# A change to a kernel

A Trainium2 kernel in Tile. Each change is traced through the code before it is run; then its result is given, and at the end why.

## The inputs

From the reference program:

~~~python
D_MODEL = 1024
BATCH = 1
SEQ = 512
DEPTH = 2
N_A_LAYERS = DEPTH // 2
N_B_LAYERS = DEPTH - N_A_LAYERS
N_DENSE_FFN = (DEPTH + 1) // 2
N_MOE_FFN = DEPTH // 2
S5_GROUP = 16
S5_GROUPS = D_MODEL // S5_GROUP
S5_STATE = 64
S5_DT_MIN = 1e-3
S5_DT_MAX = 1e-1
MLA_HEADS = 8
QK_NOPE = 128
QK_ROPE = 64
V_DIM = 128
Q_LORA = 256
KV_LORA = 128
ROPE_THETA = 10000.0
Q_BLOCK = 128
FFN_DIM = 2816
N_EXPERTS = 8
TOP_K = 2
EXPERT_DIM = 3584
ROUTE_BLOCK = 128
ALPHA = (2.0 * DEPTH) ** 0.25
BETA = (8.0 * DEPTH) ** -0.25
LN_EPS = 1e-5
RMS_EPS = 1e-6
kernel_name = 'yoco_s5_mla_moe_deepnorm'
~~~

The reference program's inputs, by name, type and shape:

~~~text
x: float32 [1, 512, 1024]
s5_lam_re: float32 [1, 64, 64]
s5_lam_im: float32 [1, 64, 64]
s5_log_step: float32 [1, 64]
s5_b_re: float32 [1, 64, 64, 16]
s5_b_im: float32 [1, 64, 64, 16]
s5_c_re: float32 [1, 64, 16, 64]
s5_c_im: float32 [1, 64, 16, 64]
s5_d: float32 [1, 1024]
s5_w_glu: float32 [1, 1024, 2048]
mla_q_w_a: float32 [1, 1024, 256]
mla_q_norm: float32 [1, 256]
mla_q_w_b: float32 [1, 256, 1536]
mla_o_w: float32 [1, 1024, 1024]
kv_w_a: float32 [1024, 192]
kv_norm: float32 [128]
kv_w_b: float32 [128, 2048]
ffn_w_in: float32 [1, 1024, 5632]
ffn_w_out: float32 [1, 2816, 1024]
moe_router: float32 [1, 1024, 8]
moe_w_in: float32 [1, 8, 1024, 7168]
moe_w_out: float32 [1, 8, 3584, 1024]
ln_g: float32 [2, 2, 1024]
ln_b: float32 [2, 2, 1024]
~~~

## The kernel

This version passes the check below. Parts that the changes do not touch are left out, as marked.

~~~python
import math
from contextlib import ExitStack
import concourse.bass as bass
import concourse.tile as tile
from concourse import mybir
F = mybir.dt.float32
R = mybir.dt.float32r
H = mybir.dt.float16
I32 = mybir.dt.int32
AF = mybir.ActivationFunctionType
OP = mybir.AluOpType
AX = mybir.AxisListType
D = 1024
KD = 8
SEQ = 512
TT = 4
G, NP, GC = 64, 64, 16
# ... lines 18 to 21 left out
HEADS = 8
NE = 8
ED = 3584
CH = 256
NCH = ED // CH
CAPS = (168, 152, 144, 136, 132, 128, 124, 120)
PLAN = ((4,), (0, 7), (1, 6), (2,), (3,), (5,))
DUE = ((0, 7), (1, 6), (2, 3), (), (5,), ())
RANKS = [r for ph in PLAN for r in ph]
LAST = RANKS[-1]
BASES = {r: sum(CAPS[q] for q in RANKS[:i]) for i, r in enumerate(RANKS)} | {LAST: 0}
SLOTS = sum(CAPS) - CAPS[LAST]
MOE = [(r, c) for ph in PLAN for c in range(NCH) for r in ph]
ALPHA = math.sqrt(2.0)
NEG = -1.0e30
WS = 1024.0
XS = 16.0
HS = 16.0
LNS = 608
# ... lines 41 to 49 left out
class Stream:
# ... lines 51 to 63 left out
    def convert(self, upto, alloc=None, eng=None, scale=None):
        nc = self.k.nc
        eng = eng or nc.vector
# ... lines 67 to 92 left out
class Kernel:
# ... lines 94 to 108 left out
    def consts(self):
# ... lines 110 to 112 left out
        nc.gpsimd.iota(jp, pattern=[[1, 128]], base=0, channel_multiplier=-1)
        self.ident = p.tile([128, 128], F, name="ident")
        nc.vector.tensor_scalar(self.ident, jp, 0.0, None, op0=OP.is_equal)
        self.identr = p.tile([128, 128], R, name="identr")
        nc.vector.tensor_scalar(self.identr, jp, 0.0, None, op0=OP.is_equal)
        self.identh = p.tile([128, 128], H, name="identh")
        nc.vector.tensor_scalar(self.identh, jp, 0.0, None, op0=OP.is_equal)
        self.maskr = p.tile([128, 128], R, name="maskr")
        nc.vector.tensor_scalar(self.maskr, jp, 0.0, NEG, op0=OP.is_gt, op1=OP.mult)
        self.before = p.tile([128, 128], H, name="before")
        nc.vector.tensor_scalar(self.before, jp, 0.0, None, op0=OP.is_gt)
        self.ones = p.tile([128, 128], H, name="ones")
        nc.vector.memset(self.ones, 1.0)
        self.sm = self.pool("small", "left")
    def small(self, shape, name, dtype=F, bufs=4):
        return self.sm.tile(shape, dtype, name=name, tag=name, bufs=bufs)
    def rsqrt(self, vs, mul, add):
        V = self.nc.vector
        n = vs[0].shape[1]
        w = [(v, *(self.small([128, 4], "rs_" + c)[:, :n] for c in "hyt")) for v in vs]
        for v, h, y, t in w:
            V.tensor_scalar(h, v, -0.5 * mul, -0.5 * add, op0=OP.mult, op1=OP.add)
        for v, h, y, t in w:
            V.tensor_scalar(y.bitcast(I32), h.bitcast(I32), -0.5, RSQRT, op0=OP.mult, op1=OP.add)
        for _ in range(3):
# ... lines 138 to 148 left out
    def load_gb(self, layer, which, eng=None):
        g = self.gbp.tile([128, 2, D], F, name="gb", tag="gb", bufs=1)
        for i, n in enumerate(("ln_g", "ln_b")):
            src = self.A[n][layer, which]
            (eng or self.nc.gpsimd).dma_start(g[:, i], bass.AP(tensor=src.tensor, offset=src.offset, ap=[[0, 128], [1, D]]))
        self.gb = g
        self.junk = self.gbp.tile([128, D], mybir.dt.bfloat16, name="junk", tag="junk", bufs=1)
    def ln(self, x, sums):
        m = self.ln_sq(x, sums)
        yield
        self.ln_norm([m])
        yield
        self.ln_gb(x)
        yield
    def ln_sq(self, x, sums):
        nc = self.nc
        V = nc.vector
        nm = self.small([128, 1], "ln_nm")
        if sums.shape[1] == 2:
            V.tensor_scalar(nm, sums[:, 0:1], sums[:, 1:2], -1.0 / D, op0=OP.add, op1=OP.mult)
        else:
            V.tensor_reduce(nm, sums, axis=AX.X, op=OP.add)
            V.tensor_scalar(nm, nm, -1.0 / D, None, op0=OP.mult)
        ss = self.small([128, 1], "ln_ss")
        nc.scalar.activation(self.junk, x, AF.Square, bias=nm, accum_out=ss)
        return x, nm, ss
    def ln_norm(self, ms):
        nc = self.nc
        rs = self.rsqrt([ss for _, _, ss in ms], 1.0 / D, 1e-5)
        nbs = [self.small([128, 1], "ln_nb") for _ in ms]
        for (x, nm, ss), r, nb in zip(ms, rs, nbs):
            nc.vector.tensor_mul(nb, nm, r)
        for (x, nm, ss), r, nb in zip(ms, rs, nbs):
# ... lines 182 to 189 stand in the diff
        return self.ps.tile([128, 512], F, name=name, tag="ps", bufs=8)
    def transpose_tt(self, src, tt):
        nc = self.nc
        for hf in range(2):
            p = self.bank()
            for i in range(4):
                k = hf * 4 + i
                nc.tensor.transpose(p[:, i * 128:(i + 1) * 128], src[:, k * 128:(k + 1) * 128], self.ident)
            pv = p.rearrange("p (k t) -> p k t", k=4)
            hi = self.xh[:, hf * 4:hf * 4 + 4, tt * 128:(tt + 1) * 128]
            nc.scalar.activation(hi, pv, AF.Copy)
            nc.vector.tensor_sub(self.xl[:, hf * 4:hf * 4 + 4, tt * 128:(tt + 1) * 128], pv, hi.bitcast(F))
    def warm(self, n):
        p = self.bank("warm").rearrange("p (a b) -> p a b", a=4)
        for _ in range(n):
            self.nc.tensor.matmul(p, self.identr, self.identr[:, None].to_broadcast([128, 4, 128]), start=True, stop=True)
    def mm3(self, out, lh, ll, rh, rl, first, last, **kw):
        mm = self.nc.tensor.matmul
        mm(out, lh, rh, start=first, stop=False, **kw)
        mm(out, lh, rl, start=False, stop=False, **kw)
        mm(out, ll, rh, start=False, stop=last, **kw)
# ... lines 211 to 215 left out
    def glu_mms(self, acc, tt, kp, w):
        ts = slice(tt * 128, (tt + 1) * 128)
        for j in range(2):
            k = 2 * kp + j
            o = k % 4 * 512
            self.mm3(acc, self.xh[:, k, ts], self.xl[:, k, ts], w[0][:, o:o + 512], w[1][:, o:o + 512], k == 0, k == KD - 1)
    def glu_quarter(self, q, st, before=None):
        acc = [self.bank("glu") for _ in range(TT)]
        for kp in range(4):
# ... lines 225 to 228 left out
            for tt in range(TT):
                self.glu_mms(acc[tt], tt, kp, w)
                if kp == 3:
                    self.glu_evac(q, tt, acc[tt])
    def glu_last(self, st):
        ws = [st.out.pop(i) for i in (6, 7)]
        ln = []
        for tt in range(TT):
            acc = self.bank("glu")
# ... lines 238 to 240 left out
            for kp in range(4):
                self.glu_mms(acc, tt, kp, ws[kp // 2])
            if tt in (1, 2):
                next(ln[tt - 1])
            if tt >= 2:
                self.transpose_tt(self.X[:, tt - 2], tt - 2)
            if tt == 3:
                next(ln[2])
            self.glu_evac(3, tt, acc)
            ln.append(self.ln(self.X[:, tt], self.lsum[:, tt]))
            next(ln[tt])
            if tt < 2:
                next(ln[tt])
        next(ln[2])
        next(ln[3])
        next(ln[3])
        return [st.out.pop(self.c_ffn + i) for i in range(2)]
    def glu_evac(self, q, tt, acc):
# ... lines 259 to 263 left out
        nc.vector.scalar_tensor_tensor(x, x, ALPHA, sg, op0=OP.mult, op1=OP.add, accum_out=self.lsum[:, tt, q:q + 1])
# ... lines 265 to 284 left out
    def ffn_f(self, f, w, t0, t1):
# ... lines 286 to 299 left out
        hh, hl = (h[:, f % 2, t0:t1] for h in self.h[f // 2])
        nc.scalar.activation(hh, sg, AF.Copy)
        nc.vector.tensor_sub(hl, sg, hh.bitcast(F))
    def slot(self, name, dtype=R, low=False):
        shape = [128, 4096 if dtype == H else 2048]
        if low:
            return self.sl.tile(shape, dtype, name=name, tag="s8", bufs=2)
        return self.sp.tile(shape, dtype, name=name, tag="s8", bufs=9)
    def pair(self):
        return self.slot("wh"), self.slot("wl")
    def ffn_out(self, st):
        nchunk = NF // 2
        acc = [[self.bank() for _ in range(2)] for _ in range(TT)]
# ... lines 313 to 319 left out
        for tt in range(TT):
# ... lines 321 to 329 left out
    def residual(self, tt, acc):
        sums = self.small([128, 2], "res_s")
        for hf in range(2):
            x = self.X[:, tt, hf * 512:(hf + 1) * 512]
            self.nc.vector.scalar_tensor_tensor(x, x, ALPHA, acc[hf], op0=OP.mult, op1=OP.add,
                                                accum_out=sums[:, hf:hf + 1])
# ... lines 336 to 367 left out
        self.ch, self.cl = view(self.slot("ch")), view(self.slot("cl"))
# ... lines 369 to 371 left out
    def mla_a(self, tt, wa):
# ... lines 373 to 384 left out
        ss = self.small([128, 2], "ss")
# ... lines 386 to 410 left out
    def mla_rope_q(self, tt, w):
# ... lines 412 to 419 left out
        q4, t2 = (r[:, i * 512:(i + 1) * 512].rearrange("p (h v n) -> p h v n", h=HEADS, v=2) for i in range(2))
# ... lines 421 to 435 left out
        for hf in range(2):
# ... lines 437 to 445 left out
        for tt in range(TT):
# ... lines 447 to 523 left out
    def mla(self, st):
        nc = self.nc
        c0 = self.c_mla
        X = self.X
        ln = []
        for tt, acc in enumerate(self.ffn_out(st)):
# ... lines 530 to 595 left out
        for h in range(HEADS + 1):
            if h == HEADS:
                wq = wk = qk = self.qa = self.ch = self.cl = None
            for qb in range(TT):
                if h:
                    low = self.mla_pt(qb)
# ... lines 602 to 628 left out
        self.lg = None
        for tt in range(TT):
# ... lines 631 to 635 left out
            acc = [self.bank() for _ in range(2)]
            for c in range(4):
                self.out_mms(acc, (self.xh[:, 2 * c:2 * c + 2], self.xl[:, 2 * c:2 * c + 2]), tt, wo[c], c == 0, c == 3)
            ln = self.residual(tt, acc)
            next(ln)
# ... lines 641 to 651 left out
        self.dump("x3", X)
    def route_setup(self):
        nc = self.nc
        self.wr = self.mp.tile([128, KD, NE], F, name="wr")
        nc.sync.dma_start(self.wr, self.A["moe_router"][0].rearrange("(k p) e -> p k e", p=128))
        self.xfh, self.xfl = (self.slot(n, H, low=True).rearrange("p (t d) -> p t d", t=TT) for n in ("xfh", "xfl"))
        self.x3t = self.slot("x3t", F).rearrange("p (b k t) -> p b k t", b=2, k=KD)
    def route_t(self, tt):
        nc = self.nc
        x = self.X[:, tt]
        xt = self.x3t[:, tt % 2]
        for hf in range(2):
            p = self.bank()
            for i in range(4):
                k = hf * 4 + i
                nc.tensor.transpose(p[:, i * 128:(i + 1) * 128], x[:, k * 128:(k + 1) * 128], self.ident)
            pv = p.rearrange("p (k t) -> p k t", k=4)
            if hf:
                nc.scalar.activation(xt[:, 4:8], pv, AF.Copy)
            else:
                nc.vector.tensor_copy(xt[:, 0:4], pv)
    def route_l(self, tt):
        nc = self.nc
        if self.lg is None:
            self.lg = self.bank("lg")
        lg = self.lg
        xt = self.x3t[:, tt % 2]
        for k in range(KD):
            nc.tensor.matmul(lg[:, tt * NE:(tt + 1) * NE], xt[:, k], self.wr[:, k], start=k == 0, stop=k == KD - 1)
    def route_x(self, tt):
        nc = self.nc
        x = self.X[:, tt]
        nc.scalar.activation(self.xfh[:, tt], x, AF.Copy, scale=XS)
        nc.vector.scalar_tensor_tensor(self.xfl[:, tt], x, XS, self.xfh[:, tt], op0=OP.mult, op1=OP.subtract)
    def route(self, lg):
        nc = self.nc
        p = self.rp
        V = nc.vector
        bc = lambda a, s: a.to_broadcast(s)
        self.iof = p.tile([128, 256], F, name="iof")
        nc.gpsimd.iota(self.iof, pattern=[[1, 256]], base=0, channel_multiplier=0,
                       allow_small_or_imprecise_dtypes=True)
        self.capb = p.tile([128, 2, NE], F, name="capb")
        for r in range(NE):
            V.memset(self.capb[:, 0, r:r + 1], float(CAPS[r]))
            V.memset(self.capb[:, 1, r:r + 1], float(BASES[r]))
        s3 = [128, TT, NE]
        def t3(name):
            return p.tile(s3, F, name=name)
        def t2(name, n=TT):
            return p.tile([128, n], F, name=name)
        ev = self.iof[:, :NE]
        em = p.tile([128, NE], F, name="em")
        V.tensor_scalar(em, ev, -64.0, None, op0=OP.add)
# ... lines 706 to 744 stand in the diff
        V.tensor_reduce(rk, gt, axis=AX.X, op=OP.add)
        rh = p.tile(s88, F, name="rh")
        V.tensor_tensor(rh, bc(rk[:, None, :], s88), bc(ev[:, :, None], s88), op=OP.is_equal)
        tmp = p.tile(s88, F, name="tmp88")
        V.tensor_mul(tmp, rh, bc(ev[:, None, :], s88))
        ordf = t2("ordf", NE)
        V.tensor_reduce(ordf, tmp, axis=AX.X, op=OP.add)
# ... lines 752 to 766 stand in the diff
            cr = t2("cr", NE)
            V.tensor_reduce(cr, tmp2, axis=AX.X, op=OP.add)
# ... lines 769 to 780 stand in the diff
            nc.scalar.activation(e, d, AF.Exp)
            g = [t2("g0"), t2("g1")]
# ... lines 783 to 788 stand in the diff
            rf = t2("rf")
            own = t2("own")
            rl = bc(rh[:, LAST, None, :], s3)
            for i in range(2):
                V.tensor_mul(t, oh[i], rl)
                V.tensor_reduce(own, t, axis=AX.X, op=OP.add)
                V.tensor_scalar(own, own, -1.0, 1.0, op0=OP.mult, op1=OP.add)
                gi = t2(f"gi{i}")
                V.tensor_mul(gi, g[i], own)
                self.gate.append(gi)
# ... lines 799 to 804 stand in the diff
            self.G = t3("Gd")
            V.tensor_mul(self.G, oh[0], bc(g[0][:, :, None], s3))
# ... lines 807 to 815 stand in the diff
        sel = self.hp.tile([128, TT, max(CAPS)], H, name="sel", tag="sel", bufs=2)
# ... lines 817 to 822 stand in the diff
        n = min(512 // cap, 4)
        for part, x in enumerate((self.xfh, self.xfl)):
            for k0 in range(0, KD, n):
                k1 = min(k0 + n, KD)
                p = self.gbank()
                for k in range(k0, k1):
                    for tt in range(TT):
                        nc.tensor.matmul(p[:, (k - k0) * cap:(k - k0 + 1) * cap], x[:, tt, k * 128:(k + 1) * 128],
                                         sel[:, tt, :cap], start=tt == 0, stop=tt == TT - 1)
                pv = p[:, :(k1 - k0) * cap].rearrange("p (k s) -> p k s", s=cap)
                if share and (part + k0 // n) % 2:
                    nc.vector.tensor_copy(t[:, part, k0:k1], pv)
                else:
                    nc.scalar.activation(t[:, part, k0:k1], pv, AF.Copy)
                if k1 == KD and part:
# ... lines 838 to 848 stand in the diff
    def moe_load(self, upto):
        nc = self.nc
        wi = self.A["moe_w_in"][0].rearrange("e (k p) (v f) -> p e k v f", p=128, v=2)
        wo = self.A["moe_w_out"][0].rearrange("e (f p) d -> p e f d", p=128)
        while self.nload < min(upto, 3 * NE * NCH):
            i, part = divmod(self.nload, 3)
            r, c = MOE[i]
            e = self.ereg[r]
            t = self.big.tile([128, 2048], F, name="mraw", tag="r8", bufs=6)
            if part < 2:
                nc.sync.dma_start(t.rearrange("p (k f) -> p k f", k=KD),
                                  wi[:, bass.ds(e, 1), :, part, c * CH:(c + 1) * CH].rearrange("p o k f -> p (o k) f"))
            else:
                nc.sync.dma_start(t.rearrange("p (f d) -> p f d", d=D),
                                  wo[:, bass.ds(e, 1), 2 * c:2 * c + 2].rearrange("p o f d -> p (o f) d"))
            self.mraw[i, part] = t
            self.nload += 1
    def moe_conv(self, i, part):
        nc = self.nc
        if i >= NE * NCH:
            return
        raw = self.mraw.pop((i, part))
        if part == 0:
            w = self.wp.tile([128, 2, 2, KD * CH], H, name="wi", tag="wf", bufs=2)
            w = [w[:, 0], w[:, 1]]
            w += [self.op.tile([128, 2 * D], H, name=n, tag=n, bufs=3) for n in ("woh", "wol")]
            self.mw[i] = w
        wih, wil, woh, wol = self.mw[i]
        hi, lo = (wih[:, part], wil[:, part]) if part < 2 else (woh, wol)
        nc.scalar.activation(hi, raw, AF.Copy, scale=WS)
        self.mlo.append((3 * i + part, lo, raw, hi))
    def moe_lo(self):
        if self.mlo:
            n, lo, raw, hi = self.mlo.pop(0)
            self.nc.vector.scalar_tensor_tensor(lo, raw, WS, hi, op0=OP.mult, op1=OP.subtract)
            self.moe_load(n + 7)
    def moe_in(self, i, ft):
        nc = self.nc
        r, c = MOE[i]
        cap = CAPS[r]
        wih, wil = self.mw[i][:2]
        xh, xl = self.xe[r]
        p = self.gbank()
        for v in range(2):
            for k in range(KD):
                s = slice(k * CH + ft * 128, k * CH + (ft + 1) * 128)
                self.mm3(p[:, v * cap:(v + 1) * cap], wih[:, v, s], wil[:, v, s], xh[:, k], xl[:, k],
                         k == 0, k == KD - 1)
        sg = self.hp.tile([128, max(CAPS)], F, name="hs", tag="hs", bufs=3)[:, :cap]
        h = self.hp.tile([128, max(CAPS)], F, name="hf", tag="hf", bufs=3)[:, :cap]
        nc.scalar.activation(sg, p[:, :cap], AF.Silu, scale=1.0 / (WS * XS))
        nc.vector.scalar_tensor_tensor(h, p[:, cap:2 * cap], HS / (WS * XS), sg, op0=OP.mult, op1=OP.mult)
        hh = self.hp.tile([128, max(CAPS)], H, name="hh", tag="hh", bufs=5)[:, :cap]
        hl = self.hp.tile([128, max(CAPS)], H, name="hl", tag="hl", bufs=5)[:, :cap]
        nc.vector.tensor_copy(hh, h)
        nc.vector.tensor_sub(hl, h, hh)
        self.mh[i, ft] = (hh, hl)
    def moe_out(self, i):
        r, c = MOE[i]
        cap = CAPS[r]
        woh, wol = self.mw.pop(i)[2:]
        direct = cap <= 128
        if c == 0:
            n = 2 if direct else 3
            self.y[r] = self.py.tile([128, n, 512], F, name=f"y{n}", tag=f"y{n}", bufs=1)
        y = self.y[r]
        for ft in range(2):
            hh, hl = self.mh.pop((i, ft))
            first, last = c == 0 and ft == 0, c == NCH - 1 and ft == 1
            if direct:
                for hf in range(2):
                    s = slice(ft * D + hf * 512, ft * D + (hf + 1) * 512)
                    self.mm3(y[:cap, hf], hh, hl, woh[:, s], wol[:, s], first, last)
                continue
            for dt in range(KD):
                b, o = divmod(dt, 3)
                s = slice(ft * D + dt * 128, ft * D + (dt + 1) * 128)
                self.mm3(y[:, b, o * cap:(o + 1) * cap], woh[:, s], wol[:, s], hh, hl, first and o == 0, last,
                         skip_group_check=True)
    def moe_y(self, r):
        nc = self.nc
        cap = CAPS[r]
        y = self.y.pop(r)
        if cap <= 128:
            yr = self.hp.tile([128, D], F, name="yr", tag="yr", bufs=2)
            for hf in range(2):
                nc.scalar.activation(yr[:cap, hf * 512:(hf + 1) * 512], y[:cap, hf], AF.Copy, scale=1.0 / (WS * HS))
            nc.gpsimd.dma_start(self.Y[BASES[r]:BASES[r] + cap], yr[:cap])
            return
        ys = self.hp.tile([128, 3, 512], F, name="ys", tag="ys", bufs=1)
        for b in range(3):
            n = (2 if b == 2 else 3) * cap
            nc.scalar.activation(ys[:, b, :n], y[:, b, :n], AF.Copy, scale=1.0 / (WS * HS))
        self.ys[r] = ys
    def moe_rows(self, r):
        nc = self.nc
        cap = CAPS[r]
        ys = self.ys.pop(r)
        for s0 in range(0, cap, 128):
            n = min(128, cap - s0)
            yr = self.hp.tile([128, D], F, name="yr", tag="yr", bufs=2)
            for hf in range(2):
                p = self.gbank()
                for i in range(4):
                    b, o = divmod(hf * 4 + i, 3)
                    nc.tensor.transpose(p[:n, i * 128:(i + 1) * 128], ys[:, b, o * cap + s0:o * cap + s0 + n], self.ident)
                nc.scalar.activation(yr[:n, hf * 512:(hf + 1) * 512], p[:n], AF.Copy)
                if hf:
                    row = BASES[r] + s0
                    nc.gpsimd.dma_start(self.Y[row:row + n], yr[:n])
# ... lines 959 to 986 stand in the diff
        self.mraw, self.mw, self.mh, self.ys, self.mlo, self.y = {}, {}, {}, {}, [], {}
        self.nload = 0
        self.moe_load(6)
        for r in PLAN[0]:
            for _ in self.dispatch(r, True):
                pass
        for part in range(3):
            self.moe_conv(0, part)
            self.moe_lo()
        self.moe_conv(1, 0)
# ... lines 997 to 1013 stand in the diff
                    work[p].pop(0)
                    done[p] -= 1
# ... lines 1016 to 1023 stand in the diff
                self.moe_in(i, 0)
                self.moe_conv(i + 1, 2)
                self.moe_lo()
                fill(i)
                self.moe_in(i, 1)
                self.moe_conv(i + 2, 0)
                self.moe_lo()
                if MOE[i][1] == NCH - 1:
                    del self.xe[MOE[i][0]]
            if i < tot:
                fill(i)
            if i > 0:
                self.moe_out(i - 1)
                r, c = MOE[i - 1]
                if c == NCH - 1 and r != LAST:
                    self.moe_y(r)
                    if r in self.ys:
                        rows.append(self.moe_rows(r))
        for w in work:
            for g in w:
                list(g)
    def finish(self):
        nc = self.nc
# ... lines 1047 to 1092 stand in the diff
    def general(self, flag):
        nc, tc = self.nc, self.tc
        V = nc.vector
        reg = nc.values_load(flag[0:1, 0:1], min_val=0, max_val=1,
                             skip_runtime_bounds_check_because="the result of a comparison")
        with tc.If(reg > 0):
            p = self.pool("general", "right")
            ps = self.pool("general_ps", None, space=bass.MemoryType.PSUM)
            xt = p.tile([128, KD, 512], F, name="gxt")
            acc = p.tile([128, TT, D], F, name="gacc")
            for tt in range(TT):
                for k in range(KD):
                    b = ps.tile([128, 512], F, name="gp", tag="gp", bufs=6)
                    nc.tensor.transpose(b[:, :128], self.X[:, tt, k * 128:(k + 1) * 128], self.ident)
                    V.tensor_copy(xt[:, k, tt * 128:(tt + 1) * 128], b[:, :128])
                V.tensor_scalar(acc[:, tt], self.X[:, tt], ALPHA, None, op0=OP.mult)
            for e in range(NE):
                wi = self.A["moe_w_in"][0, e].rearrange("(k p) (v f) -> p k v f", p=128, v=2)
                wo = self.A["moe_w_out"][0, e].rearrange("(f p) d -> p f d", p=128)
                with tc.For_i(0, ED // 128, 1) as f:
                    w = p.tile([128, KD, 2, 128], F, name="gw", tag="gw", bufs=1)
                    for v in range(2):
                        nc.sync.dma_start(w[:, :, v], wi[:, :, v, bass.ds(f * 128, 128)])
                    w2 = p.tile([128, D], F, name="gw2", tag="gw2", bufs=1)
                    nc.sync.dma_start(w2, wo[:, bass.ds(f, 1)].rearrange("p o d -> p (o d)"))
                    b = [ps.tile([128, 512], F, name="gp", tag="gp", bufs=6) for _ in range(2)]
                    for v in range(2):
                        for k in range(KD):
                            nc.tensor.matmul(b[v], w[:, k, v], xt[:, k], start=k == 0, stop=k == KD - 1)
# ... lines 1122 to 1124 left out
                    for tt in range(TT):
                        for hf in range(2):
                            y = ps.tile([128, 512], F, name="gp", tag="gp", bufs=6)
                            nc.tensor.matmul(y, h[:, tt * 128:(tt + 1) * 128], w2[:, hf * 512:(hf + 1) * 512],
                                             start=True, stop=True)
                            a = acc[:, tt, hf * 512:(hf + 1) * 512]
                            V.scalar_tensor_tensor(a, y, self.G[:, tt, e:e + 1], a, op0=OP.mult, op1=OP.add)
            for tt in range(TT):
                sums = self.small([128, 1], "fin_s")
                V.tensor_reduce(sums, acc[:, tt], axis=AX.X, op=OP.add)
                list(self.ln(acc[:, tt], sums))
                nc.sync.dma_start(self.out[0, tt * 128:(tt + 1) * 128], acc[:, tt])
            ps.release()
            p.release()
    def s5_loads(self):
        nc = self.nc
        A = self.A
# ... lines 1142 to 1151 left out
        for i, n in enumerate(("s5_b_re", "s5_b_im")):
# ... lines 1153 to 1157 left out
        for i, n in enumerate(("s5_c_re", "s5_c_im")):
            src = A[n][0].rearrange("g c p -> (g c) p").rearrange("(k q) p -> q k p", q=128)
            for r in range(2):
                nc.sync.dma_start(self.cin[:, i, :, r], src)
# ... lines 1162 to 1168 left out
    def s5_tile(self, name, shape=(128, 32), dtype=F):
        return self.r2.tile(list(shape), dtype, name="s5_" + name)
    def s5_params(self):
        nc = self.nc
        V = nc.vector
        T = self.s5_tile
# ... lines 1175 to 1177 left out
        ps = self.bank()
# ... lines 1179 to 1209 left out
        nc.scalar.activation(sh, th, AF.Sin, scale=0.5)
# ... lines 1211 to 1218 left out
        m1 = T("m1")
# ... lines 1220 to 1286 left out
    def cmul(self, eng, dst, x, cf, g0, g1, conj=False):
# ... lines 1288 to 1303 left out
        return bass.AP(tensor=x.tensor, offset=x.offset + x.ap[1][0], ap=[x.ap[0], [-x.ap[1][0], 2]] + list(x.ap[2:]))
# ... lines 1305 to 1323 left out
    def s5_a(self, eng, h):
        A = self.wp.tile([128, 2, 16, L * GC], F, name="s5_A", tag="wf", bufs=2)
        at = lambda t0, t1: A[:, :, :, t0 * GC:t1 * GC]
# ... lines 1327 to 1333 left out
    def s5_in(self, h, A, E):
        nc = self.nc
        V = nc.vector
        S = self.S
        V.memset(S[:, :, h * 16:h * 16 + 16, 0:1], 0.0)
        def trans(b, hh):
            p = self.bank()
            at = self.r3.tile([128, 2, 2, 128], F, name="s5_at", tag="s5_at", bufs=2)
# ... lines 1342 to 1348 left out
        for b in range(4):
            q = self.bank()
            for hh in range(2):
                at = nxt
                if 2 * b + hh < 7:
                    nxt = trans(b + hh, 1 - hh)
                for i in range(2):
                    g = (h * 16 + b * 4 + hh * 2 + i) * 2
                    for part in range(2):
                        o = ((hh * 2 + i) * 2 + part) * 64
                        for par in range(2):
                            rows = slice(par * 64, par * 64 + 64)
# ... lines 1361 to 1366 left out
        V = self.nc.vector
# ... lines 1368 to 1372 left out
        for part in range(2):
# ... lines 1374 to 1376 left out
        V = self.nc.vector
        hs = slice(h * 16, h * 16 + 16)
        dec = self.dec[:, hs].rearrange("p g j -> p (g j)")
        for part in range(2):
# ... lines 1381 to 1385 left out
    def s5_c(self):
        nc = self.nc
        for part in range(2):
            for hf in range(2):
# ... lines 1390 to 1394 left out
                for par in range(2):
                    rows = slice(par * 64, par * 64 + 64)
                    nc.scalar.activation(self.O[rows, part, hf * 16:hf * 16 + 16, 0:GC], pv[rows, :, par], AF.Copy,
                                         scale=-1.0 if part else 1.0)
# ... lines 1399 to 1403 left out
    def s5_dd(self):
        V = self.nc.vector
# ... lines 1406 to 1410 left out
        ps = self.bank()
# ... lines 1412 to 1418 left out
    def s5_bz(self, h):
        hs = slice(h * 16, h * 16 + 16)
        for par in range(2):
            rows = slice(par * 64, par * 64 + 64)
# ... lines 1423 to 1427 left out
    def s5_k(self, h):
        nc = self.nc
        mm = nc.tensor.matmul
        T = self.T[h]
        K = self.big.tile([128, 2, 4, 128], F, name="s5_K", tag="r8", bufs=6)
        for v in range(2):
            b = self.bank()
            for k in range(4):
# ... lines 1436 to 1439 left out
                own, late = ([[self.bz[:, part * 1024 + pr * 64 + sh:part * 1024 + pr * 64 + sh + 64]
# ... lines 1441 to 1456 left out
    def s5_y(self, dp):
# ... lines 1458 to 1460 left out
        T = self.T[dp // 2]
        halves = [slice(par * 64, par * 64 + 64) for par in range(2)]
        for i in range(2):
            dt = 2 * dp + i
            p = self.bank()
            for q in range(4):
                pr = dt * 4 + q
# ... lines 1468 to 1480 left out
            x.t[h] = self.big.tile([128, 4, 512], R, name=n, tag="r8", bufs=6)
# ... lines 1482 to 1493 left out
    def run(self):
# ... lines 1495 to 1498 left out
        self.Y = dram.tile([SLOTS, D], F, name="Y")
        psA = self.ps = self.pool("psA", None, space=bass.MemoryType.PSUM)
        self.wp = self.pool("w", "right")
        self.big = self.pool("big", "left")
        if phases != "moe":
# ... lines 1504 to 1556 left out
            self.X = self.pool("x", "left").tile([128, TT, D], F, name="X")
            nc.sync.dma_start(self.X, self.A["x"][0].rearrange("(t p) d -> p t d", p=128))
            self.gbp = self.pool("gb", "left")
            self.tp = self.pool("glu_t", "left")
            self.lsum = self.small([128, TT, 4], "lsum", bufs=1)
# ... lines 1562 to 1577 left out
            def ahead(kp):
                if kp == 2:
                    st.load(10, lambda: self.slot("raw", F))
# ... lines 1581 to 1584 left out
            self.dump("x1", self.X)
# ... lines 1586 to 1590 left out
        else:
            self.X = self.pool("x", "left").tile([128, TT, D], F, name="X")
            self.gbp = self.pool("gb", "left")
            self.mp = self.pool("mla", "left")
            self.sl = self.pool("s8_low", "right")
            self.sp = self.pool("s8", "right")
            nc.gpsimd.dma_start(self.X, self.A["x3"].rearrange("(t p) d -> p t d", p=128))
            self.route_setup()
            self.lg = None
            for tt in range(TT):
                self.route_t(tt)
                self.route_l(tt)
                self.route_x(tt)
            self.x3t = None
            self.sp.release()
# ... lines 1606 to 1616 stand in the diff
        self.py = self.pool("psY", None, space=bass.MemoryType.PSUM)
        self.xep = self.pool("xe", "left")
        self.xe = {}
# ... lines 1620 to 1626 stand in the diff
        self.xep.release()
        self.py.release()
        self.pg.release()
        self.general(flag)
        self.close()
def body(tc, A, out, dev=None):
    with tc.manual_schedule():
        Kernel(tc, A, out, dev).run()
_INS = ['x', 's5_lam_re', 's5_lam_im', 's5_log_step', 's5_b_re', 's5_b_im', 's5_c_re', 's5_c_im',
        's5_d', 's5_w_glu', 'mla_q_w_a', 'mla_q_norm', 'mla_q_w_b', 'mla_o_w', 'kv_w_a', 'kv_norm', 'kv_w_b',
        'ffn_w_in', 'ffn_w_out', 'moe_router', 'moe_w_in', 'moe_w_out', 'ln_g', 'ln_b']
_OUTS = [((1, 512, 1024), 'float32')]
def rope_table():
# ... lines 1640 to 1642 left out
    return np.stack([np.cos(ang), -np.sin(ang), np.sin(ang)], axis=1).astype(np.float32)
def kernel(**inputs):
# ... lines 1645 to 1650 left out
    aps = {n: nc.dram_tensor(f"in_{n}_dram", a.shape, mybir.dt.from_np(a.dtype), kind="ExternalInput").ap()
           for n, a in arrays.items()}
    outs = [nc.dram_tensor(f"out_{i}_dram", s, mybir.dt.from_np(_np.dtype(d)), kind="ExternalOutput").ap()
            for i, (s, d) in enumerate(_OUTS)]
# ... lines 1655 to 1658 left out
~~~

## The check

Each version is built for the chip and then run in the instruction-level simulator with its race detector on. The run must end, and the outputs must be finite and agree with the reference within bounds. A version can fail by a data race, a semaphore race, a deadlock, NaN or inf, wrong values, a read of memory that it has not written, or a refusal by the build. The simulator fills memory that was never written with NaN and refuses most reads of bytes that still belong to an earlier tile. Tile gives a tile its slot at its first write; tiles of one tag take their slots in the order in which the code first writes them, while other ready work may be reordered; a deadlock over slots is found when the kernel is built. The race detector takes semaphore waits and drains, with what follows from them, as order. Queue order serves between TensorE's matmuls and transposes, except in the row-tile case below; on another engine it does not order a compute instruction's write after an earlier compute instruction's read, whatever the distance. It also counts as data races, when nothing orders them, two engines on one PSUM bank and 32-partition quadrant, reads included; two matmuls from different row tiles of one tiling mode into one bank and quadrant; and two Pool instructions in which different Q7 cores both read or both write the same 16 partitions, the cores being counted from each operand's start partition. A wait on an engine's compute instruction covers its earlier compute instructions. Most reads of SBUF or PSUM bytes last written under another tensor's name are refused, padding included.

## Change 1, to the kernel above

~~~diff
--- before.py
+++ after.py
@@ -182,8 +182,8 @@
             nc.scalar.activation(x, x, AF.Identity, scale=r, bias=nb)
     def ln_gb(self, x, cut=LNS):
         nc = self.nc
-        g, b = self.gb[:, 0], self.gb[:, 1]
-        for eng, c in ((nc.vector, slice(0, cut)), (nc.gpsimd, slice(cut, D))):
+        g, b = self.gb[:x.shape[0], 0], self.gb[:x.shape[0], 1]
+        for eng, c in ((nc.vector, slice(0, cut)), (nc.gpsimd, slice(cut, D)))[cut == 0:]:
             eng.tensor_mul(x[:, c], x[:, c], g[:, c])
             eng.tensor_add(x[:, c], x[:, c], b[:, c])
     def bank(self, name="ps"):
@@ -706,39 +706,27 @@
         emb = bc(em[:, None, :], s3)
         lt = t3("lt")
         V.tensor_copy(lt, lg[:, :TT * NE].rearrange("p (t e) -> p t e", t=TT))
-        m, oh = [], []
-        cur = lt
-        for i in range(2):
-            mi = t2(f"m{i}")
-            V.tensor_reduce(mi, cur, axis=AX.X, op=OP.max)
-            eq = t3(f"eq{i}")
-            V.tensor_tensor(eq, cur, bc(mi[:, :, None], s3), op=OP.is_equal)
-            V.tensor_mul(eq, eq, emb)
-            ix = t2(f"ix{i}")
-            V.tensor_reduce(ix, eq, axis=AX.X, op=OP.min)
-            o = t3(f"oh{i}")
-            V.tensor_tensor(o, emb, bc(ix[:, :, None], s3), op=OP.is_equal)
-            m.append(mi)
-            oh.append(o)
-            if i == 0:
-                cur = t3("l2")
-                V.scalar_tensor_tensor(cur, o, -3.0e38, lt, op0=OP.mult, op1=OP.add)
+        m0, m1, l2 = t2("f0"), t2("f1"), t3("l2")
         M = p.tile(s3, H, name="M")
-        V.tensor_add(M, oh[0], oh[1])
+        V.tensor_reduce(m0, lt, axis=AX.X, op=OP.max)
+        V.tensor_tensor(l2, lt, bc(m0[:, :, None], s3), op=OP.is_equal)
+        V.scalar_tensor_tensor(l2, l2, -3.0e38, lt, op0=OP.mult, op1=OP.add)
+        V.tensor_reduce(m1, l2, axis=AX.X, op=OP.max)
+        V.tensor_tensor(M, lt, bc(m1[:, :, None], s3), op=OP.is_ge)
         mc = p.tile([128, TT + 1, NE], H, name="mc")
-        V.memset(mc[:, 0], 0.0)
-        for tt in range(TT):
-            V.tensor_add(mc[:, tt + 1], mc[:, tt], M[:, tt])
+        with nc.allow_low_precision("small integers"):
+            V.tensor_reduce(mc[:, TT], M.rearrange("p t e -> p e t"), axis=AX.X, op=OP.add)
         pc = self.bank()
         nc.tensor.matmul(pc[:, 0:NE], self.ones, mc[:, TT], start=True, stop=True)
+        V.memset(mc[:, 0], 0.0)
+        for tt in range(TT - 1):
+            V.tensor_add(mc[:, tt + 1], mc[:, tt], M[:, tt])
         pp = self.bank()
         nc.tensor.matmul(pp[:, :TT * NE], self.before, M.rearrange("p t e -> p (t e)"), start=True, stop=False)
         nc.tensor.matmul(pp[:, :TT * NE], self.ones, mc[:, 0:TT].rearrange("p t e -> p (t e)"), start=False, stop=True)
         s88 = [128, NE, NE]
-        cnt = t2("cnt", NE)
-        V.tensor_copy(cnt, pc[:, :NE])
         key = t2("key", NE)
-        V.scalar_tensor_tensor(key, cnt, 8.0, ev, op0=OP.mult, op1=OP.subtract)
+        V.scalar_tensor_tensor(key, pc[:, :NE], 8.0, ev, op0=OP.mult, op1=OP.subtract)
         gt = p.tile(s88, F, name="gt")
         V.tensor_tensor(gt, bc(key[:, None, :], s88), bc(key[:, :, None], s88), op=OP.is_gt)
         rk = t2("rk", NE)
@@ -752,15 +740,17 @@
         self.order = p.tile([128, NE], I32, name="order")
         V.tensor_copy(self.order, ordf)
         pm = t3("pm")
+        V.scalar_tensor_tensor(pm, pp[:, :TT * NE].rearrange("p (t e) -> p t e", t=TT), 1.0, M, op0=OP.add, op1=OP.mult)
+        self.pr = p.tile([128, TT, NE], F, name="pr")
+        s4 = [128, TT, NE, NE]
+        t4 = p.tile(s4, F, name="t4")
+        V.tensor_mul(t4, bc(rh[:, None], s4), bc(pm[:, :, None, :], s4))
+        V.tensor_reduce(self.pr, t4, axis=AX.X, op=OP.add)
+        cnt = t2("cnt", NE)
         pos = t3("pos")
-        V.tensor_copy(pos, pp[:, :TT * NE].rearrange("p (t e) -> p t e", t=TT))
-        V.scalar_tensor_tensor(pm, pos, 1.0, M, op0=OP.add, op1=OP.mult)
-        self.pr = p.tile([128, TT, NE], F, name="pr")
-        s4 = [128, NE, NE]
-        for tt in range(TT):
-            t4 = p.tile(s4, F, name="t4", tag="t4", bufs=2)
-            V.tensor_mul(t4, rh, bc(pm[:, tt, None, :], s4))
-            V.tensor_reduce(self.pr[:, tt], t4, axis=AX.X, op=OP.add)
+        def keep():
+            V.tensor_copy(cnt, pc[:, :NE])
+            V.tensor_copy(pos, pp[:, :TT * NE].rearrange("p (t e) -> p t e", t=TT))
         def late():
             tmp2 = p.tile(s88, F, name="tmp88b")
             V.tensor_mul(tmp2, rh, bc(cnt[:, None, :], s88))
@@ -769,12 +759,44 @@
             V.tensor_tensor(cr, cr, self.capb[:, 0], op=OP.is_gt)
             self.over = t2("over", 1)
             V.tensor_reduce(self.over, cr, axis=AX.X, op=OP.add)
+            two = t2("two", 1)
+            V.tensor_reduce(two, mc[:, TT], axis=AX.X, op=OP.add)
+            V.tensor_scalar(two, two, float(2 * TT), None, op0=OP.is_gt)
+            V.tensor_add(self.over, self.over, two)
+            cl = t2("cl", 1)
+            V.tensor_reduce(cl, tmp2[:, LAST], axis=AX.X, op=OP.add)
+            V.tensor_scalar(two, cl, 1.0, None, op0=OP.is_lt)
+            V.tensor_add(self.over, self.over, two)
+            self.empty = p.tile([128, CAPS[LAST]], H, name="empty")
+            V.tensor_scalar(self.empty, self.iof[:, :CAPS[LAST]], cl, None, op0=OP.is_ge)
+            self.first = t2("first")
+            V.tensor_scalar(self.first, self.pr[:, :, LAST], 1.0, None, op0=OP.is_equal)
+            yield
+            m, oh = [], []
+            cur = lt
+            for i in range(2):
+                mi = t2(f"m{i}")
+                V.tensor_reduce(mi, cur, axis=AX.X, op=OP.max)
+                eq = t3(f"eq{i}")
+                V.tensor_tensor(eq, cur, bc(mi[:, :, None], s3), op=OP.is_equal)
+                V.tensor_mul(eq, eq, emb)
+                ix = t2(f"ix{i}")
+                V.tensor_reduce(ix, eq, axis=AX.X, op=OP.min)
+                o = t3(f"oh{i}")
+                V.tensor_tensor(o, emb, bc(ix[:, :, None], s3), op=OP.is_equal)
+                m.append(mi)
+                oh.append(o)
+                yield
+                if i == 0:
+                    cur = t3("lb")
+                    V.scalar_tensor_tensor(cur, o, -3.0e38, lt, op0=OP.mult, op1=OP.add)
             V.tensor_mul(tmp2, rh, bc(self.capb[:, 1, :, None], s88))
             be = t2("be", NE)
             V.tensor_reduce(be, tmp2.rearrange("p r e -> p e r"), axis=AX.X, op=OP.add)
             row = t3("row")
             V.tensor_tensor(row, pos, bc(be[:, None, :], s3), op=OP.add)
             V.tensor_scalar(row, row, float(SLOTS - 1), None, op0=OP.min)
+            yield
             d = t2("gd")
             V.tensor_sub(d, m[1], m[0])
             e = t2("ge")
@@ -783,6 +805,7 @@
             V.tensor_scalar(g[1], e, 1.0, None, op0=OP.add)
             V.reciprocal(g[0], g[1])
             V.tensor_mul(g[1], e, g[0])
+            yield
             self.gate = []
             self.rows = []
             t = t3("trow")
@@ -799,6 +822,7 @@
                 V.tensor_mul(t, oh[i], row)
                 V.tensor_reduce(rf, t, axis=AX.X, op=OP.add)
                 V.tensor_mul(rf, rf, own)
+                yield
                 ri = p.tile([128, TT], I32, name=f"ri{i}")
                 V.tensor_copy(ri, rf)
                 self.rows.append(ri)
@@ -807,9 +831,12 @@
             V.tensor_mul(t, oh[1], bc(g[1][:, :, None], s3))
             V.tensor_add(self.G, self.G, t)
             V.tensor_mul(t, self.G, rl)
-            self.glast = t2("glast")
-            V.tensor_reduce(self.glast, t, axis=AX.X, op=OP.add)
-        return late
+            self.aux = p.tile([128, TT, 2], F, name="aux")
+            nc.gpsimd.iota(self.aux[:, :, 0], pattern=[[128, TT]], base=0, channel_multiplier=1,
+                           allow_small_or_imprecise_dtypes=True)
+            V.tensor_reduce(self.aux[:, :, 1], t, axis=AX.X, op=OP.add)
+            yield
+        return keep, late
     def dispatch(self, r, share=False):
         nc = self.nc
         cap = CAPS[r]
@@ -817,6 +844,9 @@
         for tt in range(TT):
             nc.vector.tensor_scalar(sel[:, tt, :cap], self.iof[:, 1:cap + 1], self.pr[:, tt, r:r + 1], None,
                                     op0=OP.is_equal)
+            if r == LAST:
+                nc.vector.scalar_tensor_tensor(sel[:, tt, :cap], self.empty, self.first[:, tt:tt + 1], sel[:, tt, :cap],
+                                               op0=OP.mult, op1=OP.add)
         yield
         t = self.xep.tile([128, 2 * KD * max(CAPS)], H, name="xe", tag="xe", bufs=4)[:, :2 * KD * cap]
         t = t.rearrange("p (a k s) -> p a k s", a=2, k=KD)
@@ -838,11 +868,8 @@
                     self.xe[r] = (t[:, 0], t[:, 1])
                 yield
         if r == LAST:
-            p = self.gbank()
-            for tt in range(TT):
-                nc.tensor.matmul(p[:cap, tt * 128:(tt + 1) * 128], sel[:, tt, :cap], self.identh, start=True, stop=True)
-            self.selt = self.hp.tile([128, 512], R, name="selt")
-            nc.scalar.activation(self.selt[:cap], p[:cap], AF.Copy)
+            self.sel32 = self.hp.tile([128, TT, cap], F, name="sel32")
+            nc.scalar.activation(self.sel32, sel[:, :, :cap], AF.Copy)
             yield
     def gbank(self):
         return self.pg.tile([128, 512], F, name="gu", tag="gu", bufs=3)
@@ -959,28 +986,64 @@
                 yield
     def moe_sum(self):
         nc = self.nc
-        self.acc = [self.slot("acc", F, low=True).rearrange("p (t d) -> p t d", t=2) for _ in range(2)]
-        self.acc = [a[:, t] for a in self.acc for t in range(2)]
+        V = nc.vector
+        cap = CAPS[LAST]
+        acc = [self.slot("acc", F, low=True).rearrange("p (t d) -> p t d", t=2) for _ in range(2)]
+        acc = [a[:, t] for a in acc for t in range(2)]
         for tt in range(TT):
-            nc.gpsimd.tensor_scalar(self.acc[tt], self.X[:, tt], ALPHA, None, op0=OP.mult)
+            nc.gpsimd.tensor_scalar(acc[tt], self.X[:, tt], ALPHA, None, op0=OP.mult)
+        yield
+        todo = [(tt, i) for tt in range(TT) for i in range(2)]
+        yg = []
+        room = [self.xep.tile([128, KD * max(CAPS)], F, name="yg", tag="xe", bufs=4)[:, :D] for _ in range(3)]
+        room += [self.hp.tile([128, D], F, name="yr", tag="yr", bufs=2) for _ in range(2)]
+        def gather():
+            if todo:
+                y = room[-len(todo) % 5]
+                tt, i = todo.pop(0)
+                nc.gpsimd.indirect_dma_start(out=y, out_offset=None, in_=self.Y,
+                                             in_offset=bass.IndirectOffsetOnAxis(ap=self.rows[i][:, tt:tt + 1], axis=0))
+                yg.append(y)
+        def end(tt):
+            self.ln_gb(acc[tt], 0)
+            nc.gpsimd.dma_start(self.out[0, tt * 128:(tt + 1) * 128], acc[tt])
+        for _ in range(5):
+            gather()
+        for _ in range(3):
             yield
-        yg = []
-        def add():
-            tt, i, y = yg.pop(0)
-            nc.vector.scalar_tensor_tensor(self.acc[tt], y, self.gate[i][:, tt:tt + 1], self.acc[tt], op0=OP.mult,
-                                           op1=OP.add)
+        va = self.py.tile([128, 3, 512], F, name="va", tag="y3", bufs=1)
+        m = self.sums = []
         for tt in range(TT):
             for i in range(2):
-                if len(yg) == 2:
-                    add()
-                    yield
-                y = self.hp.tile([128, D], F, name="yr", tag="yr", bufs=2)
-                nc.gpsimd.indirect_dma_start(out=y, out_offset=None, in_=self.Y,
-                                             in_offset=bass.IndirectOffsetOnAxis(ap=self.rows[i][:, tt:tt + 1], axis=0))
-                yg.append((tt, i, y))
-        for _ in range(2):
+                yield
+                sums = self.small([128, 1], "fin_s")
+                V.scalar_tensor_tensor(acc[tt], yg.pop(0), self.gate[i][:, tt:tt + 1], acc[tt], op0=OP.mult, op1=OP.add,
+                                       accum_out=sums)
+                gather()
+            m.append(self.ln_sq(acc[tt], sums))
+            if tt == 3:
+                end(1)
             yield
-            add()
+            for b in range(3):
+                n = 2 if b == 2 else 512
+                src = self.aux[:, tt] if b == 2 else acc[tt][:, b * 512:(b + 1) * 512]
+                nc.tensor.matmul(va[:cap, b, :n], self.sel32[:, tt], src, start=tt == 0, stop=tt == TT - 1)
+            if tt == 2:
+                end(0)
+            if tt % 2:
+                yield
+                self.ln_norm(m[tt - 1:tt + 1])
+        yield
+        self.va = room[0]
+        for b in range(2):
+            nc.scalar.activation(self.va[:cap, b * 512:(b + 1) * 512], va[:cap, b], AF.Copy)
+        self.tok = self.hp.tile([128, 1], I32, name="tok")
+        V.tensor_copy(self.tok[:cap], va[:cap, 2, 0:1])
+        self.gs = self.hp.tile([128, 1], F, name="gs")
+        V.tensor_scalar(self.gs[:cap], va[:cap, 2, 1:2], 1.0 / (WS * HS), None, op0=OP.mult)
+        for tt in (2, 3):
+            yield
+            end(tt)
         yield
     def moe(self, late):
         tot = len(MOE)
@@ -997,17 +1060,22 @@
         work = [[g for r in due for g in [self.dispatch(r)]] for due in DUE]
         work[-1].append(self.moe_sum())
         pieces = [sum(1 + 2 * -(-KD // min(512 // CAPS[r], 4)) + (r == LAST) for r in due) for due in DUE]
-        pieces[-1] = 13
+        pieces[-1] = 22
         phase = [p for p, ph in enumerate(PLAN) for _ in range(NCH * len(ph))]
         steps = [2 * (NCH * len(ph) - 1) for ph in PLAN]
         done = [0] * len(PLAN)
         at = [0] * len(PLAN)
         rows = []
         def fill(i):
-            if rows and next(rows[0], True) is True:
-                rows.pop(0)
             p = phase[min(i, tot - 1)]
+            for _ in range(1 + (p == len(PLAN) - 1)):
+                if rows and next(rows[0], True) is True:
+                    rows.pop(0)
             at[p] += 1
+            if p == len(PLAN) - 1 and done[p] and (rows or i == phase.index(p)):
+                steps[p] -= 1
+                at[p] -= 1
+                return
             while work[p] and done[p] * steps[p] < pieces[p] * at[p]:
                 done[p] += 1
                 if next(work[p][0], True) is True:
@@ -1016,8 +1084,8 @@
             if p == len(DUE) - 2 and not any(work[:-1]):
                 self.xfh = self.xfl = None
         for i in range(tot + 1):
-            if i == 2 * NCH:
-                late()
+            if i == NCH:
+                rows.append(late())
             if i < tot:
                 self.moe_conv(i + 1, 1)
                 self.moe_lo()
@@ -1047,46 +1115,32 @@
         V = nc.vector
         p = self.hp
         cap = CAPS[LAST]
-        bad = p.tile([128, TT + 1], H, name="bad")
-        V.tensor_copy(bad[:, TT:], self.over)
+        bad = p.tile([128, TT + 2], H, name="bad")
+        V.memset(bad, 0.0)
+        def check(i, ss):
+            ok = self.small([128, 1], "ok")[:ss.shape[0]]
+            V.tensor_scalar(ok, ss, 3.0e38, None, op0=OP.is_lt)
+            V.tensor_scalar(bad[:ss.shape[0], i:i + 1], ok, -1.0, 1.0, op0=OP.mult, op1=OP.add)
+        V.tensor_copy(bad[:, TT + 1:], self.over)
+        for tt in range(TT):
+            check(tt, self.sums[tt][2])
         y = self.y.pop(LAST)
-        yh, yl = (p.tile([128, D], R, name=n, tag="yr", bufs=2).rearrange("p (v d) -> p v d", v=2) for n in ("yh", "yl"))
+        v = self.va[:cap]
+        sums = self.small([128, 2], "res_s")[:cap]
         for hf in range(2):
-            nc.scalar.activation(yh[:cap, hf], y[:cap, hf], AF.Copy, scale=1.0 / (WS * HS))
-            V.scalar_tensor_tensor(yl[:cap, hf], y[:cap, hf], 1.0 / (WS * HS), yh[:cap, hf].bitcast(F), op0=OP.mult,
-                                   op1=OP.subtract)
-        m = []
-        def add(tt):
-            sums = self.small([128, 2], "res_s")
-            for hf in range(2):
-                b = self.gbank()
-                for i, part in enumerate((yh, yl)):
-                    nc.tensor.matmul(b, self.selt[:cap, tt * 128:(tt + 1) * 128], part[:cap, hf], start=i == 0, stop=i == 1)
-                a = self.acc[tt][:, hf * 512:(hf + 1) * 512]
-                V.scalar_tensor_tensor(a, b, self.glast[:, tt:tt + 1], a, op0=OP.mult, op1=OP.add,
-                                       accum_out=sums[:, hf:hf + 1])
-            m.append(self.ln_sq(self.acc[tt], sums))
-        def end(tt, cut):
-            self.ln_gb(self.acc[tt], cut)
-            nc.sync.dma_start(self.out[0, tt * 128:(tt + 1) * 128], self.acc[tt])
-        add(0)
-        add(1)
-        add(2)
-        self.ln_norm(m[0:2])
-        add(3)
-        end(0, 480)
-        end(1, 480)
-        self.ln_norm(m[2:4])
-        end(2, 480)
-        end(3, LNS)
-        for tt in range(TT):
-            ok = self.small([128, 1], "ok")
-            V.tensor_scalar(ok, m[tt][2], 3.0e38, None, op0=OP.is_lt)
-            V.tensor_scalar(bad[:, tt:tt + 1], ok, -1.0, 1.0, op0=OP.mult, op1=OP.add)
+            c = slice(hf * 512, (hf + 1) * 512)
+            V.scalar_tensor_tensor(v[:, c], y[:cap, hf], self.gs[:cap], v[:, c], op0=OP.mult, op1=OP.add,
+                                   accum_out=sums[:, hf:hf + 1])
+        m = self.ln_sq(v, sums)
+        self.ln_norm([m])
+        self.ln_gb(v)
+        nc.gpsimd.indirect_dma_start(out=self.out.rearrange("b s d -> (b s) d"),
+                                     out_offset=bass.IndirectOffsetOnAxis(ap=self.tok[:cap], axis=0), in_=v, in_offset=None)
+        check(TT, m[2])
         ps = self.gbank()
-        nc.tensor.matmul(ps[:, :TT + 1], self.ones, bad, start=True, stop=True)
+        nc.tensor.matmul(ps[:, :TT + 2], self.ones, bad, start=True, stop=True)
         nb = p.tile([128, 1], F, name="nb")
-        V.tensor_reduce(nb, ps[:, :TT + 1], axis=AX.X, op=OP.add)
+        V.tensor_reduce(nb, ps[:, :TT + 2], axis=AX.X, op=OP.add)
         flag = self.rp.tile([128, 1], I32, name="flag")
         V.tensor_scalar(flag, nb, 0.0, None, op0=OP.is_gt)
         return flag
@@ -1606,11 +1660,12 @@
         if phases == "dense":
             return self.close()
         self.rp = self.pool("route", "left")
-        late = self.route(self.lg)
+        keep, late = self.route(self.lg)
         self.load_gb(1, 1)
         self.ereg = [nc.values_load(self.order[0:1, r:r + 1], engines=[mybir.EngineType.SP], min_val=0, max_val=NE - 1,
                                     skip_runtime_bounds_check_because="a sum of at most one index under 8")
                      for r in range(NE)]
+        keep()
         psA.release()
         self.hp = self.pool("moe_h", "right")
         self.pg = self.pool("psG", None, space=bass.MemoryType.PSUM)
@@ -1620,7 +1675,7 @@
         self.op = self.pool("moe_out", "left")
         self.moe(late)
         flag = self.finish()
-        self.acc = None
+        self.va = None
         self.hp.release()
         self.sl.release()
         self.op.release()
~~~

### Trace

1. Hunks in order.
- `ln_gb`: slices `gb` by `x.shape[0]`; `cut == 0` drops the Vector half.
- `route`: top-2 mask `M` from `is_ge`, counts by one reduce into `mc[:, TT]`, `key` and `pm` read PSUM (`pc`, `pp`) directly, one 4-D `t4`.
- `keep` copies `pc` and `pp`; `late` becomes a generator and adds `two`, `cl`, `empty`, `first`, `aux`.
- `dispatch`: for LAST, empty slots name the first token; `sel32` replaces `selt`.
- `moe_sum`: five gather buffers (three of tag `xe`, two of `yr`), PSUM `va` on tag `y3`, layer norms, output DMAs.
- `moe`/`fill`: 22 pieces, `rows` stepped twice in the last phase, `late` queued at `i == NCH`.
- `finish`: LAST rows finished in `va` and scattered to `out`; `bad` has TT+2 columns.
- `run`: `keep()` before `psA.release()`; `self.va = None`.

2. Constants. RANKS = 4,0,7,1,6,2,3,5, so LAST = 5 and cap = 128. SLOTS = 1104 - 128 = 976. tot = 112; the last phase is i = 98..111.

3. `ln_gb` with cut 0: the tuple sliced by `[True:]` keeps only `(nc.gpsimd, slice(0, D))`. Mul then add on the same 128 partitions, SBUF only, each Q7 core on its own lanes. With v, `x.shape[0]` is 128. Closed.

4. `M`: `l2` first holds the equality mask, then `l2*-3e38 + lt`, so the maximum drops out. `m1` is second, and `lt >= m1` marks two experts. On ties M has three or more, and `two > 2*TT` raises `over`. Is `mc` read unwritten? The reduce writes `mc[:, 4]` before `pc`; memset writes 0; tt = 0,1,2 write 1..3, before `pp` reads 0:4. The fp16 reduce stands in `allow_low_precision`, with counts up to 4. Closed.

5. PSUM operands: `key` takes `pc` and SBUF `ev`; `pm` takes `pp` and SBUF `M`. One PSUM input each, as the Trainium skill demands of VectorE. `t4` is [128,4,8,8], three free dims: `rh` (0,4),(8,8),(1,8); `pm` (8,4),(0,8),(1,8). The reduce leaves [128,4,8] = `pr`. `keep()` runs before the banks go. Closed.

6. `late` order: eight yields, nine calls. Appended at i = 14, one call per fill, so it ends at the first fill of i = 18. `moe_rows(4)`, appended at i = 14 after it, takes five calls and ends near i = 20; the next `ys` writer is rank 0 at i = 41. `empty` and `first` are needed by dispatch(5) in phase 4, i = 84 onward. Written in time.

7. Empty slots: `empty` is `iof >= cl`, slot s from 0, while `sel` matches `pr == s+1`. So slots 0..cl-1 hold their tokens and the rest hold the token with pr 1. `cl < 1` raises `over`. Each `sel` column has one 1. Duplicate slots get the same xe, y, gate and token.

8. Last phase by hand. i = 98, first fill: done 0, at 1, 0 < 22, so piece 1 runs (acc scaled; `sl` freed by the last reads of `xfh` and `xfl`, in phase 4). Second fill: done 1 and i == 98, steps 25, return. Then `moe_y(3)` (cap 136) queues `moe_rows(3)` with four yields. i = 99: two calls per fill, rows still present after each; steps 24, 23. i = 100: the fifth call ends it, rows empty, at 2, piece 2 runs (23 < 44). 24 fills remain; done 22 needs 21*23 = 483 < 22*at, at 22. Yields: 1 + 3 + 12 + 2 + 1 + 2 + 1 = 22, equal to `pieces[-1] = 22`. The tail loop finishes any rest.

9. Slots for `room`: tag `xe` has 4; at i = 100 only rank 5 is live, since rank 3 was last read at i = 97. Size 1344*4 = 5376 bytes, equal to 2688*2. `yr` has 2, and `moe_rows(3)` has been written out in full first. Does another `yr` writer come later? Rank 5 does not call `moe_y` (`r != LAST`), and the new `finish` takes none. No slot cycle.

10. Gather indices: todo lengths 8,7,6,5,4 give room 2,3,4,0,1; lengths 3,2,1 give 2,3,4. Pop k precedes gather k+5 on the same buffer. room[0] is used only for pop 3, so `self.va = room[0]` overwrites a consumed buffer. The gather reads Y after every row is written; LAST rows become row 0 with gate 0.

11. `va` on `y3`: rank 3 was its last user, emptied by `moe_y(3)` at i = 98; the first matmul on `va` comes after i = 100. PSUM 3 + 2 + 3 = 8 banks. Each b has its own bank, start at tt 0 and stop at tt 3; the interleaved matmuls lie in other banks, so first_mm there clears nothing of `va`. Bank 2 is read only in columns 0:2, which n = 2 wrote. ScalarE reads banks 0 and 1, VectorE bank 2.

12. Does the matmul read acc before normalization? `ln_sq` writes only junk, nm and ss; the matmul follows; `ln_norm(m[tt-1:tt+1])` runs after it at odd tt. `end(0)` at tt 2, `end(1)` at tt 3, then 2 and 3. Correct order. Token values 0..511 through a one-hot fp32 product stay exact, and the int copy gives the row.

13. `finish`: `v = y*gs + v` with one PSUM input, two partial sums, then `ln_sq` takes the two-column branch. Tag `ln_ss` has four slots and `self.sums` names four; `ln_sq(v)` is the fifth. Does the held Python name block it? `check(tt, ...)` reads all four before, and release follows a tile's accessors; `load_gb` likewise writes a new `gb` (bufs 1) before `self.gb = g`. It closes on that reading, not on a printed release. `self.sums` also still names acc views when `self.sl.release()` runs; nothing printed makes this a fault.

14. Scatter versus `end` DMAs: both write `out`, the scatter to rows already stored. The Trainium skill says two DMAs on one queue are not ordered, so a semaphore must stand between them. No line writes one; Tile tracks write-after-write over the overlapping `out` AP and generates the wait. Repeated destination rows in the scatter keep one writer's data, and step 7 makes them equal.

15. `bad`: memset, columns 0..3 and 4 by `check`, 5 by `over`; all six written before the matmul.

16. Weighing. No certain fault was met. What remains possible is the held `self.sums` (D) and the scatter over `out` (B). The riskiest new access is the indirect write to `self.out`; Tile's dependency on the earlier `self.out[0, ...]` writes closes it, and equal duplicates keep the values right. The version is expected to pass.

Verdict before the run: it passes the check (chance of passing: 66 in 100).

### Result

The version passed the check.

## Why change 1 passed

A near version deadlocked:

~~~text
DeadlockException: Deadlock detected!
Tile yr_23888 (needed by I-23897, InstDMACopy from kernel.py::1005) is waiting for a slot of tag 'yr' (without tag= or offset=, a tile's tag is its name) of pool 'moe_h' (bufs=2); all of that tag's slots are held by yr_23877, yr_23887.
Tile mraw_24420 (needed by I-24421, InstDMACopy from kernel.py::889) is waiting for a slot of tag 'r8' of pool 'big' (bufs=6); all of that tag's slots are held by mraw_24115, mraw_24136, mraw_24197, mraw_24271, mraw_24290, mraw_24351.
If the tiles on a line above must be live at the same time, raise bufs= for their tag or give some of them another tag.
  line 1706, in kernel: with tile.TileContext(nc) as tc:
~~~

From that version to this one:

~~~diff
--- before.py
+++ after.py
@@ -928,5 +928,5 @@
         hh = self.hp.tile([128, max(CAPS)], H, name="hh", tag="hh", bufs=5)[:, :cap]
         hl = self.hp.tile([128, max(CAPS)], H, name="hl", tag="hl", bufs=5)[:, :cap]
-        nc.scalar.activation(hh, h, AF.Copy)
+        nc.vector.tensor_copy(hh, h)
         nc.vector.tensor_sub(hl, h, hh)
         self.mh[i, ft] = (hh, hl)
@@ -993,6 +993,5 @@
         for tt in range(TT):
             nc.gpsimd.tensor_scalar(acc[tt], self.X[:, tt], ALPHA, None, op0=OP.mult)
-        for _ in range(4):
-            yield
+        yield
         todo = [(tt, i) for tt in range(TT) for i in range(2)]
         yg = []
@@ -1011,6 +1010,6 @@
         for _ in range(5):
             gather()
-        yield
-        yield
+        for _ in range(3):
+            yield
         va = self.py.tile([128, 3, 512], F, name="va", tag="y3", bufs=1)
         m = self.sums = []
@@ -1062,5 +1061,5 @@
         work[-1].append(self.moe_sum())
         pieces = [sum(1 + 2 * -(-KD // min(512 // CAPS[r], 4)) + (r == LAST) for r in due) for due in DUE]
-        pieces[-1] = 24
+        pieces[-1] = 22
         phase = [p for p, ph in enumerate(PLAN) for _ in range(NCH * len(ph))]
         steps = [2 * (NCH * len(ph) - 1) for ph in PLAN]
@@ -1069,8 +1068,13 @@
         rows = []
         def fill(i):
-            if rows and next(rows[0], True) is True:
-                rows.pop(0)
             p = phase[min(i, tot - 1)]
+            for _ in range(1 + (p == len(PLAN) - 1)):
+                if rows and next(rows[0], True) is True:
+                    rows.pop(0)
             at[p] += 1
+            if p == len(PLAN) - 1 and done[p] and (rows or i == phase.index(p)):
+                steps[p] -= 1
+                at[p] -= 1
+                return
             while work[p] and done[p] * steps[p] < pieces[p] * at[p]:
                 done[p] += 1
~~~

The place most easily broken is tag `yr`, which has `bufs=2`. Both `moe_rows` and two of the five buffers in `room` use it.

In the near version one fill advances `rows[0]` once and then runs a piece whenever `done*26 < 24*at`. Rank 3's rows are queued at the end of i = 98. At the first fill of i = 100 the third `moe_rows` call writes only half (hf 0) of its second `yr`. Then 104 < 120 lets the fifth piece run, and after four bare yields that piece holds the gathers. The first room `yr` takes the finished slot. The second needs the half-written tile, whose other half and store come one fill later. That store is also a Pool DMA, behind the waiting gather.

The message fits: `yr_23888` waits, while consecutive `yr_23887` (likely its room partner) and earlier `yr_23877` (likely the row tile) hold the slots. The `mraw` line is likely a consequence.

Here `if p == len(PLAN) - 1 and done[p] and (rows or i == phase.index(p))` returns before any piece. At i = 98 it holds the second fill, when `rows` is still empty; 26 < 44 would otherwise release the gathers before rank 3's rows exist (not run). Two row calls per fill finish them by the first fill of i = 100.

The trace in hindsight. Steps 8 and 9 decided it: `rows` empties on the fifth call at i = 100 before piece 2 gathers, so both `yr` slots have had their last row write and store issued. The recount agrees: steps 26 to 23, 23 < 44, 22 yields, 483 < 484. Step 13 rested on a release that no line prints, and step 14 on Tile tracking the overlap on `out`; the pass settles both for the build and the simulator, not for the chip.

To carry over. When interleaved generators share a tag, check fill by fill that one has issued its last write and store on every slot the other needs before the other's first write enters the same queue.
